# A change to a kernel

A Trainium2 kernel in Tile. Each change is traced through the code before it is run; then its result is given, and at the end why.

## The inputs

From the reference program:

~~~python
D_MODEL = 1024
BATCH = 1
SEQ = 2048
DEPTH = 1
N_MIXERS = 3
NORM_EPS = 1e-6
RW_HEAD = 64
RW_HEADS = D_MODEL // RW_HEAD
RW_WIDTH = RW_HEADS * RW_HEAD
RW_DECAY_RANK = 64
RW_AAA_RANK = 64
RW_VRES_RANK = 32
RW_GN_EPS = 64e-5
SSD_EXPAND = 2
SSD_WIDTH = SSD_EXPAND * D_MODEL
SSD_HEAD = 64
SSD_HEADS = SSD_WIDTH // SSD_HEAD
SSD_GROUPS = 8
SSD_STATE = 128
SSD_CONV = 4
SSD_CHUNK = 128
SSD_CONV_DIM = SSD_WIDTH + 2 * SSD_GROUPS * SSD_STATE
SB_HEAD = 64
SB_HEADS = D_MODEL // SB_HEAD
SB_WIDTH = SB_HEADS * SB_HEAD
SB_BLOCK = 128
SB_SCALE = 1.0 / math.sqrt(SB_HEAD)
kernel_name = "hybrid_rwkv7_ssd_stickbreak_trunk"
_drawn_inputs = setup_inputs
def setup_inputs(seed: int = 0) -> dict:
    key = jax.random.key(seed)
    kx, k0, k1, k2, k3 = jax.random.split(key, 5)
    inputs = {"x": jax.random.normal(kx, (BATCH, SEQ, D_MODEL), jnp.float32)}
    inputs.update(_rwkv_params(k0, "l0_", value_residual=False))
    inputs.update(_mamba2_params(k1, "l1_"))
    inputs.update(_stickbreak_params(k2, "l2_"))
    inputs.update(_rwkv_params(k3, "l3_", value_residual=True))
    return inputs
def setup_inputs(seed=0):
    import zlib
    import numpy as np
    out = dict(_drawn_inputs(seed))
    spreads = {}
    factors = {'l0_w_up': 5.356, 'l0_k_k': 2.77, 'l0_gn_w': 2.712, 'l0_gn_b': 8.0}
    for name, (base, spread) in spreads.items():
        noise = np.random.default_rng([zlib.crc32(name.encode()), seed]).standard_normal(out[name].shape)
        drawn = base * np.exp(spread * noise) if base else spread * noise
        out[name] = __import__('jax').numpy.asarray(drawn.astype(out[name].dtype))
    for name, factor in factors.items():
        out[name] = (out[name] * factor).astype(out[name].dtype)
    return out
~~~

## The kernel

This version passes the check below. Parts that the changes do not touch are left out, as marked.

~~~python
import math
from collections import deque
from contextlib import ExitStack
import concourse.bass as bass
import concourse.tile as tile
from concourse import mybir
F32 = mybir.dt.float32
F32R = mybir.dt.float32r
I32 = mybir.dt.int32
BF16 = mybir.dt.bfloat16
AF = mybir.ActivationFunctionType
ALU = mybir.AluOpType
AX = mybir.AxisListType
PSUM = bass.MemoryType.PSUM
DRAM = bass.MemoryType.DRAM
P = 128
D = 1024
NCT = D // P
HEADS = 16
N = 64
NP = 8
L = 32
TB = 256
NC = TB // L
NORM_EPS = 1e-6
GN_EPS = 64e-5
PARAMS = ("norm", "mu_r", "mu_w", "mu_k", "mu_v", "mu_a", "mu_g", "w0", "a0", "k_k", "k_a", "r_k", "gn_b")
PI = {n: i for i, n in enumerate(PARAMS)}
def rwkv7_kernel(ctx, tc, a, T):
    nc = tc.nc
    NB = T // TB
    NT = T // P
# ... lines 33 to 39 stand in the diff
        if op1 is None:
            nc.vector.tensor_scalar(out=out, in0=in0, scalar1=s1, scalar2=None, op0=op0)
        else:
            nc.vector.tensor_scalar(out=out, in0=in0, scalar1=s1, scalar2=s2, op0=op0, op1=op1)
    def act(out, in_, f, **k):
        nc.scalar.activation(out, in_, f, **k)
    cpool = ctx.enter_context(tc.tile_pool(name="cpool", bufs=1))
    dram = ctx.enter_context(tc.tile_pool(name="dram", bufs=1, space=DRAM))
# ... lines 48 to 51 left out
    mask = consts[:, 256:320]
    hsel = consts[:, 320:384].rearrange("p (i c) -> p i c", i=2)
    prm = cpool.tile([P, len(PARAMS), NCT], F32, name="prm")
    nc.sync.dma_start(prm, a["params"])
    def pr(n, i):
        return prm[:, PI[n], i : i + 1]
    dprm = cpool.tile([P, 4, NCT], F32, name="dprm")
    ts(dprm[:, 0], prm[:, PI["w0"]], 0.5, None, mul)
    ts(dprm[:, 1], prm[:, PI["a0"]], 0.5, None, mul)
    ts(dprm[:, 2], prm[:, PI["k_a"]], 0.5, None, mul)
    ts(dprm[:, 3], prm[:, PI["k_a"]], -0.5, 1.0, mul, add)
    rstd = cpool.tile([P, NT], F32, name="rstd")
    v_d = dram.tile([T, D], F32, name="v_d")
    vc_d = dram.tile([T, D], F32, name="vc_d")
    g_d = [dram.tile([P, NCT, TB], F32, name=f"g_d{b}") for b in range(NB)]
    lo_d = [dram.tile([P, TB], F32, name=f"lo_d{b}") for b in range(NB)]
    mk_d = [dram.tile([NCT, P, TB], F32, name=f"mk_d{b}") for b in range(NB)]
    mr_d = [dram.tile([NCT, P, TB], F32, name=f"mr_d{b}") for b in range(NB)]
    bn_d = [dram.tile([2, P, HEADS], F32, name=f"bn_d{b}") for b in range(NB)]
    pl_d = [dram.tile([P, NC, NP], F32, name=f"pl_d{b}") for b in range(NB)]
    ra_d = [dram.tile([NC // 2, P, NP, 2, 64], F32, name=f"ra_d{b}") for b in range(NB)]
    bk_d = [dram.tile([NC // 2, P, NP, 2, 64], F32, name=f"bk_d{b}") for b in range(NB)]
    def split(hi, lo, x):
        nc.scalar.copy(hi, x)
        tt(lo, x, hi.bitcast(F32), sub)
    def rsqrt(pool, out, x, shape, nm):
        y = pool.tile(shape, F32, name=nm + "y", tag="rq", bufs=4)
        t = pool.tile(shape, F32, name=nm + "t", tag="rq", bufs=4)
        h = pool.tile(shape, F32, name=nm + "h", tag="rq", bufs=4)
        ts(y.bitcast(I32), x.bitcast(I32), -0.5, 1597463007.0, mul, add)
        ts(h, x, -0.5, None, mul)
        for it in range(3):
# ... lines 84 to 96 stand in the diff
                    s = t2.tile([P, 512], F32, name=f"{nm}s{ct}{q}", tag="t2")
                    nc.sync.dma_start(s, src[ct * P : (ct + 1) * P, sl])
                    nc.scalar.copy(hi[ct][:, sl], s)
                    tt(lo[ct][:, sl], s, hi[ct][:, sl].bitcast(F32), sub)
            return hi, lo
        bcs = [None]
        def make_bc(b, nm):
            ps = ops.tile([P, TB], F32, name=f"bcp{nm}{b}", tag="bcp")
            for q in range(2):
                dg = hp.tile([P, P], F32, name=f"dg{nm}{b}{q}", tag="dg")
                ts(dg, ident, rstd[:, 2 * b + q : 2 * b + q + 1], None, mul)
                nc.tensor.matmul(ps[:, q * P : (q + 1) * P], ones, dg, start=True, stop=True)
            bc = hp.tile([P, TB + 1], F32, name=f"bc{nm}{b}", tag="bc")
            nc.scalar.copy(bc[:, 1:], ps)
            if b == 0:
                nc.gpsimd.memset(bc[:, 0:1], 0.0)
            else:
                nc.scalar.copy(bc[:, 0:1], bcs[0][:, TB : TB + 1])
            bcs[0] = bc
            return bc
        def make_h(b, ct, bc, nm):
            x = hp.tile([P, TB + 1], F32, name=f"x{nm}{b}{ct}", tag="x")
# ... lines 119 to 123 left out
            h = hp.tile([P, TB + 1], F32, name=f"h{nm}{b}{ct}", tag="h")
# ... lines 125 to 137 left out
        def load_mix(src, nm, b):
            hi, lo = mix_tiles(nm, b)
# ... lines 140 to 145 left out
        with ExitStack() as pa:
            hp = pa.enter_context(tc.tile_pool(name="hp", bufs=2))
            ops = pa.enter_context(tc.tile_pool(name="ops", bufs=1, space=PSUM))
            sp = pa.enter_context(tc.tile_pool(name="sp", bufs=2))
            cp = pa.enter_context(tc.tile_pool(name="cp", bufs=1))
            pps = pa.enter_context(tc.tile_pool(name="pps", bufs=3, space=PSUM))
            wl = cp.tile([P, NCT, P], F32, name="wl")
# ... lines 153 to 157 left out
            wv = wg = None
            for b in range(NB):
                ms = cp.tile([P, 2], F32, name=f"ms{b}", tag="ms")
                for q in range(2):
                    xn = sp.tile([P, D], F32, name=f"xn{b}{q}", tag="xn", bufs=1)
                    nc.scalar.dma_start(xn, a["x"][(2 * b + q) * P : (2 * b + q + 1) * P, :])
                    jk = sp.tile([P, D], BF16, name=f"jk{b}{q}", tag="jk", bufs=1)
                    act(jk, xn, AF.Square, accum_out=ms[:, q : q + 1])
                ms2 = cp.tile([P, 2], F32, name=f"msb{b}", tag="ms2")
                ts(ms2, ms, 1.0 / D, NORM_EPS, mul, add)
# ... lines 168 to 171 left out
                lps = pps.tile([P, TB], F32, name=f"lps{b}", tag="lps", bufs=1)
                for ct in range(NCT):
                    h, dx, xt = make_h(b, ct, bc, "a")
                    nc.tensor.matmul(lps, wl[:, ct], h, start=(ct == 0), stop=False)
                    nc.tensor.matmul(lps, mwl[:, ct], dx, start=False, stop=(ct == NCT - 1))
                    stt(xt, dx, pr("mu_v", ct), h, mul, add)
                    split(mvh[ct], mvl[ct], xt)
                    for nm, dst in (("k", mk_d), ("r", mr_d)):
                        mo = hp.tile([P, TB], F32, name=f"mo{nm}{b}{ct}", tag="mo")
                        stt(mo, dx, pr("mu_" + nm, ct), h, mul, add)
                        nc.sync.dma_start(dst[b][ct], mo)
                    stt(dx, dx, pr("mu_g", ct), h, mul, add)
                    split(mgh[ct], mgl[ct], dx)
                lo = sp.tile([P, TB], F32, name=f"lo{b}", tag="lo")
                act(lo[0:64], lps[0:64], AF.Tanh)
# ... lines 187 to 194 stand in the diff
                        ps = pps.tile([P, 512], F32, name=f"vps{b}{q}{n}", tag="vg")
                        proj(ps, lambda c: mvh[c][:, q * P : (q + 1) * P], lambda c: mvl[c][:, q * P : (q + 1) * P],
                             lambda c: wv[0][c][:, ns], lambda c: wv[1][c][:, ns])
                        vo = t2.tile([P, 8, N], F32, name=f"vo{b}{q}{n}", tag="t2")
                        nc.scalar.copy(vo, ps.rearrange("p (h n) -> p h n", n=N))
                        nc.sync.dma_start(v_d[rows, ns].rearrange("t (h n) -> t h n", n=N), vo)
                        mn = sp.tile([P, 8], F32, name=f"mn{b}{q}{n}", tag="mn")
                        nc.vector.tensor_reduce(mn, vo, AX.X, add)
                        ts(mn, mn, 1.0 / N, None, mul)
                        vc = t2.tile([P, 8, N], F32, name=f"vc{b}{q}{n}", tag="t2")
# ... lines 205 to 211 stand in the diff
                    sl = slice(i * P, (i + 1) * P)
                    proj(ps, lambda c: wg[0][c][:, sl], lambda c: wg[1][c][:, sl], lambda c: mgh[c], lambda c: mgl[c])
                    go = sp.tile([P, TB], F32, name=f"go{b}{i}", tag="go")
                    act(go, ps, AF.Tanh, scale=0.5)
                    stt(go, go, 1.0, ps, add, mul)
                    nc.sync.dma_start(g_d[b][:, 4 * (i % 2) + i // 2], go)
        with ExitStack() as pb:
            def pool(n, bufs, **k):
                return pb.enter_context(tc.tile_pool(name=n, bufs=bufs, reuse_waits="tile", **k))
            tp, kp, sm = pool("tp", 5), pool("kp", 10), pool("sm", 1)
            kps, aps_ = pool("kps", 3, space=PSUM), pool("aps", 1, space=PSUM)
            uph = sm.tile([P, D], F32R, name="uph")
            upl = sm.tile([P, D], F32R, name="upl")
            selb = sm.tile([80, NP * P], BF16, name="selb")
            for q in range(2):
                qs = slice(q * 512, (q + 1) * 512)
# ... lines 228 to 230 left out
                s = t2.tile([P, 512], F32, name=f"sels{q}", tag="t2")
                nc.scalar.dma_start(s[0:80], a["sel"][:, qs])
                nc.scalar.copy(selb[:, qs], s[0:80])
            rmask = sm.tile([P, NC, L], BF16, name="rmask")
            nc.gpsimd.memset(rmask, 1.0)
            nc.gpsimd.memset(rmask[:, :, 0:1], 0.0)
            rsT = sm.tile([80, TB], BF16, name="rsT")
            nc.gpsimd.memset(rsT, 0.0)
# ... lines 239 to 250 stand in the diff
                proj(ps, lambda c: wk[0][c][:, sl], lambda c: wk[1][c][:, sl], lambda c: mh[c], lambda c: ml[c])
                k = kp.tile([P, TB], F32, name=f"k{b}{p}", tag="k")
                nc.scalar.copy(k, ps)
                sq = tp.tile([P, TB], F32, name=f"sq{b}{p}", tag="sq", bufs=2)
                act(sq, ps, AF.Square, scale=pr("k_k", p))
                ks[b, p], sqs[b, p] = k, sq
            def sums(dst, src, b, p0):
                for p in range(p0, p0 + 2):
                    i, j = divmod(p, 4)
                    nc.tensor.matmul(dst[32 * j : 32 * j + 32], hsel[:, i], src.pop((b, p)), start=(i == 0), stop=(i == 1),
                                     tile_position=(0, 32 * j))
            def tokenmajor(src, b, nm):
                c = tp.tile([P, TB], F32, name=f"{nm}c{b}", tag="t")
                nc.scalar.copy(c, src)
                tr = aps_.tile([P, 2, 4, 32], F32, name=f"{nm}t{b}", tag="rb")
                for q in range(2):
                    nc.tensor.transpose(tr[:, q].rearrange("p j x -> p (j x)"), c[:, q * P : (q + 1) * P], ident)
                return tr[:, :, :, 0:4]
            def rs_a(b):
                tr = tokenmajor(st.pop(("ss", b)), b, "ss")
                ss = sm.tile([P, 2, 16], F32, name=f"ss{b}", tag="ss")
                ts(ss.rearrange("p q (j x) -> p q j x", x=4), tr, 1e-24, None, ALU.max)
                rs = sm.tile([P, 2, 16], F32, name=f"rsk{b}", tag="rsk")
                rsqrt(sm, rs, ss, [P, 2, 16], f"rk{b}")
                st["rs", b] = rs
            def rs_b(b):
                rs = st.pop(("rs", b))
                tr = aps_.tile([P, TB], F32, name=f"rtp{b}", tag="rb")
                for q in range(2):
                    nc.tensor.transpose(tr[0:16, q * P : (q + 1) * P], rs[:, q], ident)
                r1 = sm.tile([16, TB], F32, name=f"r1{b}", tag="r1")
                r2 = sm.tile([16, TB], BF16, name=f"r2{b}", tag="r2")
                nc.scalar.copy(rsT[0:16], tr[0:16])
                tt(r1, tr[0:16], rsT[0:16], sub)
                nc.scalar.copy(r2, r1)
                nc.scalar.copy(rsT[32:48], r2)
                tt(rsT[64:80], r1, r2, sub)
            def bn_out(b):
                tr = tokenmajor(st.pop(("bn", b)), b, "bn")
                bn = sm.tile([P, 2, HEADS], F32, name=f"bn{b}", tag="bn")
                for h in range(2):
                    nc.vector.tensor_copy(bn[:, :, 8 * h : 8 * h + 8].rearrange("p q (i j) -> p q i j", j=4),
                                          tr.rearrange("p q j (i h) -> p q h i j", h=2)[:, :, h])
                nc.sync.dma_start(bn_d[b].rearrange("q p h -> p q h"), bn)
            def load_lo(b):
# ... lines 296 to 298 left out
                xl = sm.tile([P, TB], F32R, name=f"xl{b}", tag="xl")
                split(xh, xl, s)
                st["lo", b] = xh, xl
                st["pl", b] = sm.tile([P, NC, NP], F32, name=f"plast{b}", tag="plast", bufs=2)
                st["bn", b] = aps_.tile([P, TB], F32, name=f"bnp{b}", tag="bnp")
            def chain_a(b, p):
                sl = slice(p * P, (p + 1) * P)
                xh, xl = st["lo", b]
# ... lines 307 to 319 stand in the diff
                act(ei, th, AF.Exp, scale=-1.0)
                e = tp.tile([P, NC, L + 1], F32, name=f"e{b}{p}", tag="e", bufs=1)
                nc.gpsimd.memset(e[:, :, 0:1], 1.0)
# ... lines 323 to 329 stand in the diff
                us[b, p] = u
                st["ch"] = th, ei, e, ta
            def chain_b(b, p):
                th, ei, e, ta = st["ch"]
                u, k = us[b, p], ks.pop((b, p))
                sl = slice(p * P, (p + 1) * P)
                rb = aps_.tile([P, TB], F32, name=f"rb{b}{p}", tag="rb")
                nc.tensor.matmul(rb, selb[:, sl], rsT, start=True, stop=True)
                kn = th
                stt(kn, k, pr("k_k", p), rb, mul, mul)
                ra = t2.tile([P, NC, 64], F32, name=f"ra{b}{p}", tag="t2")
                bk = t2.tile([P, NC, 64], F32, name=f"bk{b}{p}", tag="t2")
                ko = 0 if p < 4 else L
                tt(ra[:, :, L:], c3(kn), e[:, :, 0:L], mul)
                stt(bk[:, :, L - ko : 2 * L - ko], c3(kn), -0.5, c3(ta), mul, mul)
                tt(u, k, u, mul)
                tt(bk[:, :, ko : ko + L], c3(u), c3(ei), mul)
                mh, ml = st["mr", b]
# ... lines 348 to 356 stand in the diff
                    if b >= 0:
                        load_lo(b)
                    n = 0
                    def k_next():
                        nonlocal n
# ... lines 362 to 367 stand in the diff
                        if b >= 0:
                            chain_a(b, p)
                        k_next()
                        if p == 0:
                            k_next()
                            if b > 0:
                                sums(st["bn", b - 1], us, b - 1, 6)
                            if b >= 0:
                                rs_b(b)
# ... lines 377 to 383 stand in the diff
                            sums(st["ss", b + 1], sqs, b + 1, p)
                    if b + 1 < NB:
                        st["mr", b + 1] = load_mix(mr_d, "m1", b + 1)
                        rs_a(b + 1)
                    if b >= 0:
                        nc.sync.dma_start(pl_d[b], st["pl", b])
                sums(st["bn", NB - 1], us, NB - 1, 6)
                bn_out(NB - 1)
# ... lines 392 to 401 stand in the diff
            nc.gpsimd.memset(st, 0.0)
# ... lines 403 to 410 stand in the diff
            for ct in range(NCT):
                for q in range(2):
                    qs = slice(q * 512, (q + 1) * 512)
# ... lines 414 to 431 stand in the diff
            bns[g] = s2.tile([P, NC, 4], F32, name=f"bn{g}", tag="bn", bufs=3)
# ... lines 433 to 471 stand in the diff
                    bkt[g, i] = tbp.tile([P, 2, NP, 64], F32, name=f"bt{g}{i}", tag="bt")
                bt = bkt[g, i]
                ps = tps.tile([P, 4, P], F32, name=f"tps{g}{i}{w}", tag="tps")
                for p in range(4):
                    nc.tensor.transpose(ps[:, p], bks[g, i][:, 4 * w + p].rearrange("p c n -> p (c n)"), ident)
                with urgent():
                    for j in range(2):
                        for h in range(2):
# ... lines 480 to 511 stand in the diff
            i, j = divmod(c, 2)
# ... lines 513 to 552 stand in the diff
                        nc.scalar.copy(uv[rb, j, 4 * w : 4 * w + 4], gu[rb, 1])
        def r_d(ch, w):
            g, c, i, j, m, uv, ra = parts(ch)
            bt = bkt[g, i]
            dp = sps.tile([P, 4, N], F32, name=f"dp{ch}_{w}", tag="dp")
            for p in range(4):
                for h in range(2):
                    H = slice(64 * h, 64 * h + 64)
                    nc.tensor.matmul(dp[H, p], bt[H, j, 4 * w + p], uv[H, j, 4 * w + p], start=True, stop=True)
            with urgent():
                tt(S[w], S[w], dp, add)
                return tt(S[w], S[w], pls[g][:, c, 4 * w : 4 * w + 4][:, :, None].broadcast_to([P, 4, N]), mul)
        def r_y(ch):
            g, c, i, j, m, uv, ra = parts(ch)
            y = ybank[:, ch % 2]
            for p in range(4):
# ... lines 569 to 575 stand in the diff
            if c % 4 == 0:
                ys[t] = yp.tile([P, 4, 4, N], F32, name=f"y{t}", tag="y", bufs=2)
            with urgent():
                nc.scalar.copy(ys[t][:, c % 4], y)
        def tail_dve(t):
            y = ys[t]
            def big(nm):
                return yp.tile([P, 2, 4, N], F32, name=f"{nm}{t}", tag="big", bufs=2)
            def sml(nm):
                return yp.tile([P, 4, 4], F32, name=f"{nm}{t}", tag="sml", bufs=3)
            def bc(z):
                return z[:, :, :, None].broadcast_to([P, 2, 4, N])
            bn = bns[t // 2][:, 4 * (t % 2) : 4 * (t % 2) + 4]
            var, rst = sml("var"), sml("rst")
            hs = [slice(0, 2), slice(2, 4)]
            for i, x in enumerate(hs):
                sq = big(f"sq{i}_")
                act(sq, y[:, x], AF.Square)
                nc.vector.tensor_reduce(var[:, x], sq, AX.X, add)
            ts(var, var, 1.0 / N, GN_EPS, mul, add)
            rsqrt(yp, rst, var, [P, 4, 4], f"gr{t}")
            tok = v_d[t * P : (t + 1) * P].rearrange("(c t) (k x) -> t c k x", t=L, k=4)
            for i, x in enumerate(hs):
                v = big(f"v{i}_")
                for k in range(4):
                    nc.sync.dma_start(v[32 * k : 32 * k + 32].rearrange("t c p n -> t c (p n)"), tok[:, x, k])
                tt(y[:, x], y[:, x], bc(rst[:, x]), mul)
                tt(y[:, x], y[:, x], gw[:, None].broadcast_to([P, 2, 4, N]), mul)
                tt(v, v, bc(bn[:, x]), mul)
                tt(y[:, x], y[:, x], v, add)
        def tail_pe(t):
            y = ys.pop(t)
            b, q = t // 2, t % 2
            st = {}
            orow = slice(t * P, (t + 1) * P)
            def tr(k):
# ... lines 612 to 663 stand in the diff
                pro = g + 1 < NB
                if c == 0 and pro:
                    load_g(g + 1)
                    for i in range(4):
                        todo["m", i] = deque()
                        todo["t", i] = deque()
                nslot = 0
                def slot():
# ... lines 672 to 674 left out
                    if pro:
                        for kind, i in plan.get(k, ()):
                            if kind == "m" and not todo["m", i]:
                                load_q(g + 1, i)
                                todo["m", i].extend(prod_m(g + 1, i))
                                todo["t", i].extend(prod_t(g + 1, i))
                            todo[kind, i].popleft()[1]()
                    for k0, t in ((26, 2 * g), (8, 2 * g - 1)):
                        if t >= 0 and k0 <= k < k0 + 2:
                            if k == k0:
                                tails[t] = tail_pe(t)
# ... lines 686 to 692 stand in the diff
                    last = r_d(ch - 1, 1)
                    r_y(ch - 1)
                    if c == 4 and pro:
                        invert(g + 1, last.ins)
                    if c % 4 == 0:
                        tail_dve(ch // 4 - 1)
                    if ch % 2 == 0:
                        if ch // 2 + 1 < NCH // 2:
                            load_v(ch // 2 + 1)
                r_state(ch, 0)
                slot()
                r_u(ch, 0)
                slot()
                r_state(ch, 1)
                r_d(ch, 0)
                slot()
                r_u(ch, 1)
# ... lines 710 to 712 left out
            tail_dve(2 * NB - 1)
            while outs:
                outs.popleft()()
            tr, mm = tail_pe(2 * NB - 1)
            for fn in tr + mm:
                fn()
def layout(inputs, np):
    f = lambda k: np.asarray(inputs[k], dtype=np.float32) if inputs[k].dtype != np.float32 else np.asarray(inputs[k])
    x = f("x")[0]
    T = x.shape[0]
# ... lines 723 to 753 left out
def kernel(**inputs):
# ... lines 755 to 758 left out
    T = arrays["x"].shape[0]
# ... lines 760 to 766 left out
~~~

## The check

Each version is built for the chip and then run in the instruction-level simulator with its race detector on. The run must end, and the outputs must be finite and agree with the reference within bounds. A version can fail by a data race, a semaphore race, a deadlock, NaN or inf, wrong values, a read of memory that it has not written, or a refusal by the build. The simulator fills memory that was never written with NaN and refuses most reads of bytes that still belong to an earlier tile. Tile gives a tile its slot at its first write; tiles of one tag take their slots in the order in which the code first writes them, while other ready work may be reordered; a deadlock over slots is found when the kernel is built.

## Change 1, to the kernel above

~~~diff
--- before.py
+++ after.py
@@ -33,7 +33,7 @@
     NCH = T // L
     mul, add, sub = ALU.mult, ALU.add, ALU.subtract
     def stt(out, in0, s, in1, op0, op1):
-        nc.vector.scalar_tensor_tensor(out=out, in0=in0, scalar=s, in1=in1, op0=op0, op1=op1)
+        return nc.vector.scalar_tensor_tensor(out=out, in0=in0, scalar=s, in1=in1, op0=op0, op1=op1)
     def tt(out, in0, in1, op):
         return nc.vector.tensor_tensor(out=out, in0=in0, in1=in1, op=op)
     def ts(out, in0, s1, s2, op0, op1=None):
@@ -84,13 +84,79 @@
             tt(t, y, y, mul)
             tt(t, t, h, mul)
             stt(y if it < 2 else out, t, 1.5, y, add, mul)
+    ras, bks, ms_, zs, live, new = {}, {}, {}, {}, {}, {}
+    wa = ctx.enter_context(tc.tile_pool(name="wa", bufs=NCT))
+    def slot_a(tag, shape):
+        return lambda nm: wa.tile(shape, F32, name=nm, tag=tag)
+    new["r"] = slot_a("h", [P, NP, 2, 64])
+    new["m"] = slot_a("l", [P, 2, 2, 4, 64])
+    def urgent():
+        return tc.high_priority(offset=100000)
+    def load_q(g, i, what="kr"):
+        for x, t, d in (("k", bks, bk_d), ("r", ras, ra_d)):
+            if x in what:
+                t[g, i] = new[x](f"l{x}{g}{i}")
+                nc.sync.dma_start(t[g, i], d[g][i])
+    def prt(h, w):
+        o = 64 * h + 32 * w
+        return slice(o, o + 32), slice(64 * h + 32 * (1 - w), 64 * h + 32 * (1 - w) + 32)
+    def prod_m(g, i):
+        out = []
+        def mm(j, w):
+            if j == 0 and w == 0:
+                ms_[g, i] = new["m"](f"m{g}{i}")
+                if i == 0 and g:
+                    zs[g] = new["z"](f"z{g}")
+            m = ms_[g, i]
+            if w == 0:
+                live["mps"] = new["mps"](f"mps{g}{i}{j}")
+            ps = live["mps"]
+            for p in range(4):
+                for h in range(2):
+                    H = slice(64 * h, 64 * h + 64)
+                    nc.tensor.matmul(ps[H, w, p], bks[g, i][H, 4 * w + p, j], ras[g, i][H, 4 * w + p, j], start=True, stop=True)
+            if w == 1:
+                with urgent():
+                    tt(m[:, :, j].rearrange("p w x c -> p w x c"), ps, mask[:, None, None, :].broadcast_to([P, 2, 4, 64]), mul)
+                if j == 1:
+                    nd = dram.tile([32, L, L], F32, name=f"nd{g}_{i}")
+                    for h in range(2):
+                        for v in range(2):
+                            o = 16 * h + 8 * v
+                            nc.sync.dma_start(nd[o : o + 8].rearrange("x s t -> s x t"),
+                                              m[prt(h, v)[1], v, :, :, L:].rearrange("s c p t -> s (c p) t"))
+                    nc.sync.dma_start(zs[g][32 * i : 32 * i + 32], nd)
+        for j in range(2):
+            for w in range(2):
+                out.append((0.65, lambda j=j, w=w: mm(j, w)))
+        return out
+    def invert(g, after=None):
+        z = zs.pop(g)
+        with tc.issue_after(after) if after is not None else ExitStack():
+            substitute(g, z)
+        qd = dram.tile([P, L, L], F32, name=f"qd{g}")
+        nc.sync.dma_start(qd, z)
+        for i in range(4):
+            for h in range(2):
+                for w in range(2):
+                    o = 32 * i + 16 * h + 8 * w
+                    nc.sync.dma_start(ms_[g, i][prt(h, w)[1], w, :, :, L:].rearrange("s c p t -> s (c p) t"),
+                                      qd[o : o + 8].rearrange("x s t -> s x t"))
+    def substitute(g, z):
+        for j in range(L - 2, 0, -1):
+            w = L - 1 - j
+            tm = new["tm"](f"tm{g}{j}")
+            t3 = tm[:, 0 : j * w].rearrange("p (s t) -> p s t", t=w)
+            tt(t3, z[:, 0:j, j : j + 1].broadcast_to([P, j, w]), z[:, j : j + 1, j + 1 :].broadcast_to([P, j, w]), mul)
+            tt(z[:, 0:j, j + 1 :], z[:, 0:j, j + 1 :], t3, add)
+        nc.vector.memset(z.rearrange("p s t -> p (s t)")[:, 0 : L * L : L + 1], 1.0)
     with ExitStack() as p0:
-        wpool = p0.enter_context(tc.tile_pool(name="wpool", bufs=16))
+        wb = p0.enter_context(tc.tile_pool(name="wb", bufs=NCT))
         mix = p0.enter_context(tc.tile_pool(name="mix", bufs=NCT))
         t2 = p0.enter_context(tc.tile_pool(name="t2", bufs=4))
-        def load_w(src, nm):
-            hi = [wpool.tile([P, D], F32R, name=f"{nm}h{ct}", tag="wh") for ct in range(NCT)]
-            lo = [wpool.tile([P, D], F32R, name=f"{nm}l{ct}", tag="wl") for ct in range(NCT)]
+        def load_w(src, nm, pool):
+            hi = [pool.tile([P, D], F32R, name=f"{nm}h{ct}", tag="h") for ct in range(NCT)]
+            lo = [pool.tile([P, D], F32R, name=f"{nm}l{ct}", tag="l") for ct in range(NCT)]
             for q in range(2):
                 sl = slice(q * 512, (q + 1) * 512)
                 for ct in range(NCT):
@@ -187,8 +253,8 @@
                 nc.scalar.copy(lo[64:128], lps[64:128])
                 nc.sync.dma_start(lo_d[b], lo)
                 if wv is None:
-                    wv = load_w(a["w_v"], "wv")
-                    wg = load_w(a["w_g"], "wg")
+                    wv = load_w(a["w_v"], "wv", wa)
+                    wg = load_w(a["w_g"], "wg", wb)
                 for n in range(2):
                     for q in range(2):
                         rows, ns = slice((2 * b + q) * P, (2 * b + q + 1) * P), slice(n * 512, (n + 1) * 512)
@@ -205,7 +271,7 @@
                         tt(vc, vo, mn[:, :, None].broadcast_to([P, 8, N]), sub)
                         nc.sync.dma_start(vc_d[rows, ns].rearrange("t (h n) -> t h n", n=N), vc)
                 if b == NB - 1:
-                    wk = load_w(a["w_k"], "wk")
+                    wk = load_w(a["w_k"], "wk", wa)
                     mk = load_mix(mk_d, "m0", 0)
                 for i in range(NCT):
                     ps = pps.tile([P, TB], F32, name=f"gps{b}{i}", tag="vg")
@@ -239,12 +305,12 @@
             C = -0.5 * math.exp(-0.5)
             cb = sm.tile([P, 1], F32, name="cb")
             nc.gpsimd.memset(cb, C)
-            wr = load_w(a["w_r"], "wr")
+            wr = load_w(a["w_r"], "wr", wb)
             c3 = lambda z: z.rearrange("p (c l) -> p c l", l=L)
             ks, sqs, us, st = {}, {}, {}, {}
             def k_proj(b, p):
                 if p == 0:
-                    st["ss", b] = aps_.tile([P, TB], F32, name=f"ssp{b}", tag="ssp")
+                    st["ss", b] = aps_.tile([P, 2, TB], F32, name=f"ssp{b}", tag="ssp")[:, 0]
                 sl = slice(p * P, (p + 1) * P)
                 mh, ml = st["mk", b]
                 ps = kps.tile([P, TB], F32, name=f"kps{b}{p}", tag="kr")
@@ -307,13 +373,13 @@
                 plast = st["pl", b]
                 def t_(nm):
                     return tp.tile([P, TB], F32, name=f"{nm}{b}{p}", tag="t")
-                wa = [aps_.tile([P, TB], F32, name=f"wa{j}_{b}{p}", tag=f"wa{j}") for j in range(2)]
+                wup = [aps_.tile([P, TB], F32, name=f"wa{j}_{b}{p}", tag=f"wa{j}") for j in range(2)]
                 for k, (l, r) in enumerate(((uph, xh), (uph, xl), (upl, xh))):
                     for j in range(2):
                         H = slice(64 * j, 64 * j + 64)
-                        nc.tensor.matmul(wa[j], l[H, sl], r[H], start=(k == 0), stop=(k == 2))
+                        nc.tensor.matmul(wup[j], l[H, sl], r[H], start=(k == 0), stop=(k == 2))
                 th = t_("th")
-                act(th, wa[0], AF.Tanh, scale=0.5, bias=dprm[:, 0, p : p + 1])
+                act(th, wup[0], AF.Tanh, scale=0.5, bias=dprm[:, 0, p : p + 1])
                 act(th, th, AF.Identity, scale=C, bias=cb)
                 nc.vector.tensor_tensor_scan(th, rmask.rearrange("p c l -> p (c l)"), th, 0.0, mul, add)
                 ei = t_("ei")
@@ -323,7 +389,7 @@
                 act(e[:, :, 1:], c3(th), AF.Exp)
                 nc.gpsimd.tensor_copy(plast[:, :, p], e[:, :, L])
                 ta = t_("ta")
-                act(ta, wa[1], AF.Tanh, scale=0.5, bias=dprm[:, 1, p : p + 1])
+                act(ta, wup[1], AF.Tanh, scale=0.5, bias=dprm[:, 1, p : p + 1])
                 u = tp.tile([P, TB], F32, name=f"u{b}{p}", tag="u", bufs=3)
                 act(u, ta, AF.Identity, scale=dprm[:, 2, p : p + 1], bias=dprm[:, 3, p : p + 1])
                 stt(ta, ta, 1.0, ei, add, mul)
@@ -348,9 +414,13 @@
                 ps = kps.tile([P, TB], F32, name=f"rps{b}{p}", tag="kr")
                 proj(ps, lambda c: wr[0][c][:, sl], lambda c: wr[1][c][:, sl], lambda c: mh[c], lambda c: ml[c])
                 tt(ra[:, :, 0:L], c3(ps), e[:, :, 1:], mul)
-                stt(u, ps, pr("r_k", p), u, mul, mul)
+                last = stt(u, ps, pr("r_k", p), u, mul, mul)
                 for z, d in ((ra, ra_d), (bk, bk_d)):
                     nc.sync.dma_start(d[b][:, :, p].rearrange("i p c l -> p i c l"), z.rearrange("p (i c) l -> p i c l", c=2))
+                return last
+            new["k"] = slot_a("h", [P, NP, 2, 64])
+            new["z"] = slot_a("l", [P, L, L])
+            new["mps"] = lambda nm: aps_.tile([P, 2, 4, 64], F32, name=nm, tag="ssp")
             with tc.manual_schedule(engines={mybir.EngineType.PE}):
                 st["mk", 0] = mk
                 for b in range(-1, NB):
@@ -362,6 +432,13 @@
                         if b + 1 < NB and n < NP:
                             k_proj(b + 1, n)
                             n += 1
+                    if b == NB - 1:
+                        for what in "kr":
+                            for i in range(4):
+                                load_q(0, i, what)
+                        zs[0] = new["z"]("z0")
+                        tm0 = wa.tile([P, D], F32, name="tm0", tag="l")
+                        new["tm"] = lambda nm: tm0
                     for p in range(NP):
                         if p == NP - 1 and b + 2 < NB:
                             st["mk", b + 2] = load_mix(mk_d, "m0", b + 2)
@@ -377,7 +454,12 @@
                         if p == 1 and b > 0:
                             bn_out(b - 1)
                         if b >= 0:
-                            chain_b(b, p)
+                            last = chain_b(b, p)
+                        if b == NB - 1 and 1 <= p <= 4:
+                            for _, fn in prod_m(0, p - 1):
+                                fn()
+                        if b == NB - 1 and p == 6:
+                            invert(0, last.ins)
                         if p % 2 == 0 and p and b >= 0:
                             sums(st["bn", b], us, b, p - 2)
                         if p % 2 == 0 and b + 1 < NB:
@@ -392,10 +474,16 @@
     with ExitStack() as p1:
         def pool(n, bufs, **k):
             return p1.enter_context(tc.tile_pool(name=n, bufs=bufs, reuse_waits="tile", **k))
-        rap, bp, zp, mp, tbp, uvp, s2, c1, yp = (pool("rap", 7), pool("bp", 3), pool("zp", 1), pool("mp", 7), pool("tbp", 6),
-                                                 pool("uvp", 2), pool("s2", 2), pool("c1", 1), pool("yp", 1))
-        gups, sps, tps = pool("gups", 1, space=PSUM), pool("sps", 1, space=PSUM), pool("tps", 2, space=PSUM)
+        wop, tbp, bp, zp, uvp, s2, c1, yp = (pool("wop", 1), pool("tbp", 5), pool("bp", 3), pool("zp", 1), pool("uvp", 2),
+                                             pool("s2", 2), pool("c1", 1), pool("yp", 1))
+        sps, tps = pool("sps", 1, space=PSUM), pool("tps", 2, space=PSUM)
         ybank = sps.tile([P, 2, 4, N], F32, name="ybank")
+        gbank = sps.tile([P, 2, 4, N], F32, name="gbank")
+        gs = c1.tile([P, 4, N], F32, name="gs")
+        new["k"] = lambda nm: bp.tile([P, NP, 2, 64], F32, name=nm, tag="bk")
+        new["z"] = lambda nm: zp.tile([P, L, L], F32, name=nm, tag="z")
+        new["tm"] = lambda nm: zp.tile([P, 240], F32, name=nm, tag="tm")
+        new["mps"] = lambda nm: sps.tile([P, 2, 4, 64], F32, name=nm, tag="mps")
         S = []
         for w in range(2):
             st = c1.tile([P, 4, N], F32, name=f"S{w}")
@@ -403,8 +491,8 @@
             S.append(st)
         gw = c1.tile([P, 4, N], F32, name="gw")
         gb = c1.tile([P, NCT], F32, name="gb")
-        woh = c1.tile([P, NCT, D], F32R, name="woh")
-        wol = c1.tile([P, NCT, D], F32R, name="wol")
+        woh = wop.tile([P, NCT, D], F32R, name="woh")
+        wol = wop.tile([P, NCT, D], F32R, name="wol")
         def load_wo():
             nc.scalar.dma_start(gw, a["gn_w"].rearrange("p (h n) -> p h n", n=N))
             nc.vector.tensor_copy(gb.rearrange("p (j q) -> p j q", j=2), prm[:, PI["gn_b"]].rearrange("p (q j) -> p j q", j=2))
@@ -414,18 +502,10 @@
                     s = yp.tile([P, 512], F32, name=f"wos{ct}{q}", tag="big", bufs=2)
                     nc.scalar.dma_start(s, a["w_out"][ct * P : (ct + 1) * P, qs])
                     split(woh[:, ct, qs], wol[:, ct, qs], s)
-        ras, bks, ms_, bkt, zs = {}, {}, {}, {}, {}
-        pls, bns, ys, uvs, live = {}, {}, {}, {}, {}
+        bkt = {}
+        pls, bns, ys, uvs = {}, {}, {}, {}
         tails, outs = {}, deque()
-        PACE = {0: 6, 8: 0, 14: 0, 16: 0, 18: 0, 20: 0}
-        def urgent():
-            return tc.high_priority(offset=100000)
-        def load_q(g, i):
-            r = rap.tile([P, NP, 2, 64], F32, name=f"rl{g}{i}", tag="ra")
-            nc.sync.dma_start(r, ra_d[g][i])
-            k = bp.tile([P, NP, 2, 64], F32, name=f"bl{g}{i}", tag="bk")
-            nc.sync.dma_start(k, bk_d[g][i])
-            ras[g, i], bks[g, i] = r, k
+        PACE = {0: 18}
         def load_g(g):
             pls[g] = s2.tile([P, NC, NP], F32, name=f"pl{g}", tag="pl")
             nc.sync.dma_start(pls[g], pl_d[g])
@@ -433,39 +513,6 @@
             tok = bn_d[g].rearrange("q (c t) h -> t (q c) h", t=L)
             for k in range(4):
                 nc.sync.dma_start(bns[g][32 * k : 32 * k + 32], tok[:, :, 4 * k : 4 * k + 4])
-        def rows(h, w):
-            o = 64 * h + 32 * w
-            return slice(o, o + 32), slice(64 * h + 32 * (1 - w), 64 * h + 32 * (1 - w) + 32)
-        def prod_m(g, i):
-            out = []
-            def mm(j, w):
-                if j == 0 and w == 0:
-                    ms_[g, i] = mp.tile([P, 2, 2, 4, 64], F32, name=f"m{g}{i}", tag="m")
-                    if i == 0:
-                        zs[g] = zp.tile([P, L, L], F32, name=f"z{g}", tag="z")
-                m = ms_[g, i]
-                if w == 0:
-                    live["mps"] = sps.tile([P, 2, 4, 64], F32, name=f"mps{g}{i}{j}", tag="mps")
-                ps = live["mps"]
-                for p in range(4):
-                    for h in range(2):
-                        H = slice(64 * h, 64 * h + 64)
-                        nc.tensor.matmul(ps[H, w, p], bks[g, i][H, 4 * w + p, j], ras[g, i][H, 4 * w + p, j], start=True, stop=True)
-                if w == 1:
-                    with urgent():
-                        tt(m[:, :, j].rearrange("p w x c -> p w x c"), ps, mask[:, None, None, :].broadcast_to([P, 2, 4, 64]), mul)
-                    if j == 1:
-                        nd = dram.tile([32, L, L], F32, name=f"nd{g}_{i}")
-                        for h in range(2):
-                            for v in range(2):
-                                o = 16 * h + 8 * v
-                                nc.sync.dma_start(nd[o : o + 8].rearrange("x s t -> s x t"),
-                                                  m[rows(h, v)[1], v, :, :, L:].rearrange("s c p t -> s (c p) t"))
-                        nc.sync.dma_start(zs[g][32 * i : 32 * i + 32], nd)
-            for j in range(2):
-                for w in range(2):
-                    out.append((0.65, lambda j=j, w=w: mm(j, w)))
-            return out
         def prod_t(g, i):
             def tr(w):
                 if w == 0:
@@ -480,32 +527,12 @@
                             nc.scalar.copy(bt[64 * h : 64 * h + 64, j, 4 * w : 4 * w + 4],
                                            ps[64 * j : 64 * j + 64, :, 64 * h : 64 * h + 64])
             return [(0.45, lambda: tr(0)), (0.45, lambda: tr(1))]
-        def invert(g, after=None):
-            z = zs.pop(g)
-            with tc.issue_after(after) if after is not None else ExitStack():
-                substitute(g, z)
-            qd = dram.tile([P, L, L], F32, name=f"qd{g}")
-            nc.sync.dma_start(qd, z)
-            for i in range(4):
-                for h in range(2):
-                    for w in range(2):
-                        o = 32 * i + 16 * h + 8 * w
-                        nc.sync.dma_start(ms_[g, i][rows(h, w)[1], w, :, :, L:].rearrange("s c p t -> s (c p) t"),
-                                          qd[o : o + 8].rearrange("x s t -> s x t"))
-        def substitute(g, z):
-            for j in range(L - 2, 0, -1):
-                w = L - 1 - j
-                tm = zp.tile([P, 240], F32, name=f"tm{g}{j}", tag="tm", bufs=2)
-                t3 = tm[:, 0 : j * w].rearrange("p (s t) -> p s t", t=w)
-                tt(t3, z[:, 0:j, j : j + 1].broadcast_to([P, j, w]), z[:, j : j + 1, j + 1 :].broadcast_to([P, j, w]), mul)
-                tt(z[:, 0:j, j + 1 :], z[:, 0:j, j + 1 :], t3, add)
-            nc.vector.memset(z.rearrange("p s t -> p (s t)")[:, 0 : L * L : L + 1], 1.0)
         def load_v(d):
             uv = uvp.tile([P, 2, NP, N], F32, name=f"uv{d}", tag="uv")
             tok = vc_d[d * 2 * L : (d + 1) * 2 * L].rearrange("(c t) (h w x) -> t c h w x", t=L, h=2, w=2)
             for h in range(2):
                 for w in range(2):
-                    nc.sync.dma_start(uv[rows(h, w)[0], :, 4 * w : 4 * w + 4].rearrange("t c p n -> t c (p n)"), tok[:, :, h, w])
+                    nc.sync.dma_start(uv[prt(h, w)[0], :, 4 * w : 4 * w + 4].rearrange("t c p n -> t c (p n)"), tok[:, :, h, w])
             uvs[d] = uv
         def parts(ch):
             g, c = divmod(ch, NC)
@@ -513,40 +540,38 @@
             return g, c, i, j, ms_[g, i], uvs[ch // 2], ras[g, i]
         def r_state(ch, w):
             g, c, i, j, m, uv, ra = parts(ch)
-            gu = gups.tile([P, 2, 4, N], F32, name=f"gu{ch}_{w}", tag=f"gu{w}")
+            gu = gbank
             y = ybank[:, ch % 2]
             for p in range(4):
                 for h in range(2):
-                    rk, rb = rows(h, w)
+                    rk, rb = prt(h, w)
                     nc.tensor.matmul(gu[rb, 0, p], m[rk, w, j, p, L:], uv[rk, j, 4 * w + p], start=(p == 0), stop=False,
                                      tile_position=(rk.start, rb.start))
             for p in range(4):
                 for h in range(2):
                     H = slice(64 * h, 64 * h + 64)
-                    rk, rb = rows(h, w)
+                    rk, rb = prt(h, w)
                     nc.tensor.matmul(gu[rb, 0, p], ra[H, 4 * w + p, j, L:], S[w][H, p], start=False, stop=(p == 3),
                                      tile_position=(64 * h, rb.start))
                 for h in range(2):
                     H = slice(64 * h, 64 * h + 64)
-                    rk, rb = rows(h, w)
+                    rk, rb = prt(h, w)
                     nc.tensor.matmul(y[rk, p], ra[H, 4 * w + p, j, 0:L], S[w][H, p], start=(p == 0), stop=False,
                                      tile_position=(64 * h, rk.start))
-            gs = s2.tile([P, 4, N], F32, name=f"gs{ch}_{w}", tag="gs", bufs=2)
             with urgent():
                 for h in range(2):
-                    nc.scalar.copy(gs[rows(h, w)[1]], gu[rows(h, w)[1], 0])
-            live[ch, w] = gu, gs
+                    nc.scalar.copy(gs[prt(h, w)[1]], gu[prt(h, w)[1], 0])
         def r_u(ch, w):
             g, c, i, j, m, uv, ra = parts(ch)
-            gu, gs = live.pop((ch, w))
+            gu = gbank
             for p in range(4):
                 for h in range(2):
-                    rk, rb = rows(h, w)
+                    rk, rb = prt(h, w)
                     nc.tensor.matmul(gu[rb, 1, p], m[rb, w, j, p, L:], gs[rb, p], start=True, stop=True,
                                      tile_position=(rb.start, rb.start))
             with urgent():
                 for h in range(2):
-                    rb = rows(h, w)[1]
+                    rb = prt(h, w)[1]
                     if h == 0:
                         nc.vector.tensor_copy(uv[rb, j, 4 * w : 4 * w + 4], gu[rb, 1])
                     else:
@@ -569,7 +594,7 @@
                 for w in range(2):
                     for h in range(2):
                         H = slice(64 * h, 64 * h + 64)
-                        rk = rows(h, w)[0]
+                        rk = prt(h, w)[0]
                         nc.tensor.matmul(y[rk, p], m[H, w, j, p, 0:L], uv[H, j, 4 * w + p], start=False, stop=(p == 3),
                                          tile_position=(64 * h, rk.start))
             t = ch // 4
@@ -612,52 +637,51 @@
                 if k == 0:
                     st["oh"] = yp.tile([P, NCT, P], F32R, name=f"oh{t}", tag="oh")
                     st["ol"] = yp.tile([P, NCT, P], F32R, name=f"ol{t}", tag="ol")
-                    st["g"] = yp.tile([P, NCT, P], F32, name=f"gt{t}", tag="gt")
-                    nc.sync.dma_start(st["g"], g_d[b][:, :, q * P : (q + 1) * P])
-                oh, ol, gt = st["oh"], st["ol"], st["g"]
+                oh, ol = st["oh"], st["ol"]
+                gt = yp.tile([P, NCT, 2 * L], F32, name=f"gt{t}{k}", tag="gt")
+                nc.sync.dma_start(gt, g_d[b][:, :, q * P + 64 * k : q * P + 64 * k + 64])
                 ps = tps.tile([P, 2, 2, P], F32, name=f"yt{t}{k}", tag="tps")
                 for c in range(2):
                     for j in range(2):
                         nc.tensor.transpose(ps[:, c, j], y[:, 2 * k + c, 2 * j : 2 * j + 2].rearrange("p x n -> p (x n)"), ident)
                 tok = slice(64 * k, 64 * k + 64)
-                v4 = lambda z: z[:, :, tok].rearrange("p e (c t) -> p e c t", t=L)
+                gv = gt.rearrange("p e (c t) -> p e c t", t=L)
                 pv = ps.rearrange("p c j (x t) -> p (j x) c t", t=L)
                 with urgent():
                     tt(pv, pv, gb[:, :, None, None].broadcast_to([P, NCT, 2, L]), add)
-                    tt(v4(gt), pv, v4(gt), mul)
-                    nc.scalar.copy(oh[:, :, tok], gt[:, :, tok])
-                    tt(ol[:, :, tok], gt[:, :, tok], oh[:, :, tok].bitcast(F32), sub)
-            def mm(n, ct):
+                    tt(gv, pv, gv, mul)
+                    nc.scalar.copy(oh[:, :, tok], gt)
+                    tt(ol[:, :, tok], gt, oh[:, :, tok].bitcast(F32), sub)
+            def mm(n, ct, k):
                 ns = slice(n * 512, (n + 1) * 512)
-                if ct == 0:
-                    st[n] = sps.tile([P, 512], F32, name=f"ops{t}{n}", tag="ops")
+                if ct == 0 and k == 0:
+                    st[n] = sps.tile([P, 512], F32, name=f"ops{t}{n}", tag="ops", bufs=2)
                     st["x", n] = yp.tile([P, 512], F32, name=f"xr{t}{n}", tag="xr", bufs=2)
                     nc.sync.dma_start(st["x", n], a["x"][orow, ns])
                 ps, oh, ol = st[n], st["oh"], st["ol"]
                 e = 4 * (ct % 2) + ct // 2
-                for k, (l, r) in enumerate(((oh, woh), (oh, wol), (ol, woh))):
-                    nc.tensor.matmul(ps, l[:, e], r[:, ct, ns], start=(ct == 0 and k == 0), stop=(ct == NCT - 1 and k == 2))
-                if ct == NCT - 1:
+                l, r = ((oh, woh), (oh, wol), (ol, woh))[k]
+                nc.tensor.matmul(ps, l[:, e], r[:, ct, ns], start=(ct == 0 and k == 0), stop=(ct == NCT - 1 and k == 2))
+                if ct == NCT - 1 and k == 2:
                     x = st["x", n]
                     with urgent():
                         stt(x, ps, 0.5, x, mul, add)
                     nc.sync.dma_start(a["out"][orow, ns], x)
-            return [lambda: tr(0), lambda: tr(1)], [lambda n=n, ct=ct: mm(n, ct) for n in range(2) for ct in range(NCT)]
+            return ([lambda: tr(0), lambda: tr(1)],
+                    [lambda n=n, ct=ct, k=k: mm(n, ct, k) for n in range(2) for ct in range(NCT) for k in range(3)])
         plan = {}
-        for k, ss in ((("m", 0), (0, 0, 1, 1)), (("m", 1), (2, 2, 3, 3)), (("m", 2), (5, 5, 6, 6)), (("m", 3), (10, 10, 11, 11)),
-                      (("t", 0), (4, 4)), (("t", 1), (7, 8)), (("t", 2), (13, 14)), (("t", 3), (19, 20))):
+        for k, ss in ((("m", 0), (0, 1, 1, 2)), (("m", 1), (3, 4, 4, 5)), (("m", 2), (6, 7, 7, 8)), (("m", 3), (9, 10, 10, 11)),
+                      (("t", 0), (12, 13)), (("t", 1), (14, 15)), (("t", 2), (17, 18)), (("t", 3), (25, 26))):
             for x in ss:
                 plan.setdefault(x, []).append(k)
         with tc.manual_schedule(engines={mybir.EngineType.PE}):
             load_g(0)
             for i in range(4):
-                load_q(0, i)
-                for _, fn in prod_m(0, i) + prod_t(0, i):
+                for _, fn in prod_t(0, i):
                     fn()
-            invert(0)
-            load_wo()
             for d in range(min(2, NCH // 2)):
                 load_v(d)
+            load_wo()
             todo = {}
             for ch in range(NCH):
                 g, c = divmod(ch, NC)
@@ -686,7 +710,7 @@
                             tails[t][0][k - k0]()
                         if t >= 0 and k == k0 + 4:
                             outs.extend(tails.pop(t)[1])
-                    for _ in range(PACE.get(k, 1)):
+                    for _ in range(PACE.get(k, 2 + k % 2)):
                         if outs:
                             outs.popleft()()
                 if ch:
~~~

### Trace

1. Hunks in order.
- `stt` returns its instruction.
- `wa` pool (8 bufs, tags "h" and "l") opens on `ctx`. `load_q`, `prod_m`, `invert` and `substitute` move up and take tiles through `new[...]`; `rows` becomes `prt`.
- `wpool` splits into `wa` (wv, wk) and `wb` (wg, wr).
- The "ssp" tile grows to [P,2,TB]; `wa[j]` is renamed `wup[j]`; `chain_b` returns its last `stt`.
- At `b == NB - 1`, group 0's loads, products and inversion run inside the projection phase.
- Phase 1: pools re-cut, `gbank` and one `gs` replace `gu`/`gs` tiles, `tm` gets one buffer, `gt` is halved, "ops" gets 2 banks.
- The output matmuls are split into 48 steps, and `plan` and `PACE` are rewritten.

2. Space in phase 1, in bytes.
- cpool: 1536 (consts to column 384) + 416 + 128 + 64 = 2144. wa: 16 × 4096 = 65536. wop: 65536.
- tbp: 5 × 4096 = 20480. bp: 3 × 4096 = 12288. zp: 4096 + 960 = 5056. uvp: 8192.
- s2: 512 + 384 = 896. c1: 1024 + 2048 + 1024 + 32 = 4128.
- yp: big 4096, sml 192, rq 256, y 8192, oh and ol 8192, gt 2048, xr 4096 = 27072.
- Sum 211328. The Trainium skill's SBUF page gives 224 − 16 = about 208 KiB, so it fits by about 1,500 bytes on the printed tiles. A fourth 4 KiB buffer anywhere would not fit.

3. PSUM. Phase 1: ybank, gbank, mps, dp, two ops, two tps = 8 banks. Projection phase: three kr, plus ssp, bnp, rb, wa0, wa1 = 8. `mps` under tag "ssp" is 2 × 4 × 64 × 4 = 2048 bytes, one bank. Both phases fit.

4. Does one `gbank` for both w let one group's `start` wipe another's partial sum? `prt(h, 0)[1]` is partitions 32–63 and 96–127; `prt(h, 1)[1]` is 0–31 and 64–95. The Trainium skill's PSUM page puts the clear at bank × 32-partition quadrant, so w=0 and w=1 never meet. Within one w, `r_u` starts after `gs` has been copied from `gu[..., 0]`, so its clears hit a finished group. Nothing is lost there. `gs` splits on the same partitions, and `gs[rb, p]` reads exactly what `nc.scalar.copy(gs[prt(h, w)[1]], ...)` wrote.

5. Early group 0. At b = 7 = NB−1, `k_proj(b + 1, n)` is skipped, so wk's last reader lies in iteration 6. Tag "h": eight wk tiles give way to k00..k03 and r00..r03. Tag "l": m00..m03, z0 and tm0, six of eight. The sources `bk_d[0]` and `ra_d[0]` were written by `chain_b(0, p)` in iteration 0. The ss tile of block 7 was consumed by `rs_a(7)` at the end of iteration 6, so "ssp" is free for `mps`. Each `mps` waits for the multiply by `mask` of the one before it, which depends on no later PE work. `invert(0, last.ins)` at p=6 follows all of `prod_m(0, 0..3)` (p=1..4). These orders hold.

6. `tm` with one buffer: the largest j·w is 15·16 = 240, which matches the tile. Each tm is written, read by the next add, then freed; DVE carries both in order. No cycle.

7. Tags "h" and "l" in phase 1. The r10..r13 loads take the slots of k00..k03, last read by `prod_t(0, i)` at the head of the phase. m10, m11 take the two unused "l" slots; m12, m13 take z0's and tm0's after the inversion. Later groups need 4 + 4 = 8 of each. Sufficient.

8. Tag "bk" in phase 1. How many of `bks[g+1, i]` are live at once? The pool is `pool("bp", 3)` and `new["k"] = lambda nm: bp.tile(..., tag="bk")`, so three slots. A tile is filled at the first "m" step of its i (`load_q(g + 1, i)`) and last read by the second "t" step, the transposes of `bks[g, i][:, 4 * w + p]`. The new plan for g=0, building group 1:
- k=0: load bk(1,0), slot 0; M steps at 0,1,1,2.
- k=3: load bk(1,1), slot 1; M steps at 3,4,4,5.
- k=6: load bk(1,2), slot 2; M steps at 6,7,7,8.
- k=9: load bk(1,3). `(("t", 0), (12, 13))` has not been issued, so bk(1,0), bk(1,1) and bk(1,2) all still have pending readers. No slot is free.

The old plan put t0 at 4,4 and t1 at 7,8, before m2 at 5 and m3 at 10 respectively; then at most two were live.

9. Can anything release a slot? bk(1,3)'s load waits for bk(1,0)'s release, which needs the transposes of `prod_t(1, 0)` at k=12 and 13. Those are PE instructions. The matmuls of `prod_m(1, 3)`, issued at k=9, read `bks[1, 3]`, so they wait for that load. Both lie inside `with tc.manual_schedule(engines={mybir.EngineType.PE})`, which keeps PE in the written order; TensorE also completes matmuls in program order. So k=9's matmul precedes k=12's transpose on PE and waits for it: matmul → load → slot → transpose → matmul.

10. Could hidden lines break the cycle? The lines computing `k` inside `slot()` are left out. The counts to 26 and `PACE` over k fit four slots in each of eight chunks, rising, so 9 comes before 12. `todo[kind, i]` is filled only by that i's own "m" branch, and its `load_q(g + 1, i)` always takes a fresh "k" tile. Group 0 escapes because its k tiles came from `wa`; group 1 is the first to use `bp` and needs four.

11. Remaining places. `gt` is read through `gv` with 64 columns, matching its DMA of `q * P + 64 * k`. tbp with 5: t0 at 12 takes the spare, t1 at 14 the slot of bt(g,0), done by c=2; t2 at 17 follows c=4's first `r_d`, t3 at 25 follows c=6's. These fit. `mm(n, ct, k)` keeps `start` at ct=0,k=0 and `stop` at ct=7,k=2, with each n in its own bank.

12. Forecast. The bank sharing, reused weight slots and space sum hold. The reordered plan holds four "bk" tiles across a three-slot pool, with the releasing reads later on the same fixed-order PE stream. That cycle is independent of timing and should be found when slots are assigned in the build, before any value exists. Residual doubt lies in the unseen slot numbering and in space with only about 1,500 bytes to spare.

Verdict before the run: it deadlocks (chance of passing: 4 in 100).

### Result

The version deadlocked.

~~~text
DeadlockException: Deadlock detected!
Tile lk13_13185 (needed by I-13186, InstDMACopy from kernel.py::99) is waiting for a slot of tag 'bk' of pool 'bp' (bufs=3); all of that tag's slots are held by lk10_12805, lk11_12910, lk12_13059.
Tile gt01_13973 (needed by I-13974, InstDMACopy from kernel.py::642) is waiting for a slot of tag 'gt' of pool 'yp' (bufs=1); all of that tag's slots are held by gt00_13952.
Tile pl2_14103 (needed by I-14104, InstDMACopy from kernel.py::511) is waiting for a slot of tag 'pl' of pool 's2' (bufs=2); all of that tag's slots are held by pl0_12613, pl1_12772.
Tile xr10_14823 (needed by I-14824, InstDMACopy from kernel.py::660) is waiting for a slot of tag 'xr' of pool 'yp' (bufs=2); all of that tag's slots are held by xr00_14086, xr01_14275.
Tile bn3_15639 (needed by I-15640, InstDMACopy from kernel.py::515) is waiting for a slot of tag 'bn' of pool 's2' (bufs=3); all of that tag's slots are held by bn0_12615, bn1_12774, bn2_14105.
Tile lr21_14345 (needed by I-14346, InstDMACopy from kernel.py::99) is waiting for a slot of tag 'h' of pool 'wa' (bufs=8); all of that tag's slots are held by lr01_11775, lr02_11777, lr03_11779, lr10_12807, lr11_12912, lr12_13061, lr13_13187, lr20_14212.
Tile uv3_13606 (needed by I-13607, InstDMACopy from kernel.py::535) is waiting for a slot of tag 'uv' of pool 'uvp' (bufs=2); all of that tag's slots are held by uv1_12701, uv2_13129.
If the tiles on a line above must be live at the same time, raise bufs= for their tag or give some of them another tag.
  line 787, in kernel: with tile.TileContext(nc, schedule_with_timeline_sim=True) as tc, ExitStack() as ctx:
~~~

## Trying a fix

Steps 8 and 9 of the trace found it. `lk13` is the fourth group 1 load; `lk10`, `lk11` and `lk12` hold all 3 buffers of 'bk', and the transposes that free `lk10` stand at 12, behind the products at 9 on PE. A repair must put them before 9, since step 2 leaves about 1,500 bytes, too few for a fourth buffer.

~~~diff
--- before.py
+++ after.py
@@ -672,5 +672,5 @@
         plan = {}
         for k, ss in ((("m", 0), (0, 1, 1, 2)), (("m", 1), (3, 4, 4, 5)), (("m", 2), (6, 7, 7, 8)), (("m", 3), (9, 10, 10, 11)),
-                      (("t", 0), (12, 13)), (("t", 1), (14, 15)), (("t", 2), (17, 18)), (("t", 3), (25, 26))):
+                      (("t", 0), (5, 6)), (("t", 1), (14, 15)), (("t", 2), (17, 18)), (("t", 3), (25, 26))):
             for x in ss:
                 plan.setdefault(x, []).append(k)
~~~

With both `prod_t(g + 1, 0)` steps at 5 and 6, the first 'bk' slot has its last reader on PE before the load at 9. The fifth `tbp` buffer is free by then, as `bt(g-1, 3)` was last read by `r_d` at the head of chunk 0. Space and PSUM totals stay. The output steps drain late, holding 'oh' and 'gt', but their matmuls wait for nothing behind them. Left-out slot numbering and a fault hidden by the first remain risks. Chance of passing: 84 in 100.

The patched version passed the check.

The patched version passed, so the cycle is gone for this check; it was not run on a chip. The patch cures the fault and gives up only the first quarter's late transposes, whose `tbp` tile is now taken at 5. "A repair must put them before 9" is too strong: the fourth load could instead move past 13, ahead of `invert` at `c == 4`. That numbering, and the late drain of the output steps, rest on left-out lines.

## Why change 1 failed

A slot frees only after its tile's last access, here its last reader. Under `manual_schedule` PE keeps the written order, so such a reader on PE must stand before any PE instruction that needs the slot's next tile. The rule comes from the slots and the code's order.

The original kernel also had `pool("bp", 3)`, but its `t0` at 4,4 and `t1` at 7,8 kept at most two tiles live. Its group 0 released each tile through `prod_t(0, i)` before the next load.

On a chip. The build stops while the instructions are being ordered, so no program exists and nothing reaches a chip.

The trace in hindsight. The forecast was right, and by the real cause. Steps 8 and 9 decided it: step 8 counted four 'bk' tiles against three slots, and step 9 closed the cycle. The recounts of 211328 bytes, about 1,500 spare and eight PSUM banks hold.

Step 10 rested on left-out lines for how `k` is formed; the message bears out its order. The patched version keeps the pools, `gbank`, the single `tm` buffer and the reuse of `wa`, so for this check the doubts about them, and step 12's doubt about space, are settled. The passing run showed no second fault.

To carry over. When a change reorders a schedule of producers and consumers on an engine kept in written order, count at each load the tiles of its tag, the new one included, whose releasing reads stand behind the first instruction there that needs the new one, and compare that with the tag's `bufs`. Do it for every group that uses the pool, the first included, since an earlier group may take its tiles elsewhere.
